# Two-layer transformer trunk: differential attention, windowed pooling, squared-ReLU MLPs

A Trainium2 kernel in raw Bass, and a series of changes to it. Each change is traced through the code, then its result is given.

Weights arrive in slabs of four pieces in `raw`; ScalarE rounds each piece into `w_hi` and VectorE (GpSimd for slab `MLP1`) subtracts to get `w_lo`, in two slots chosen by slab parity, so that `three` can form fp32-like products from high and low parts. Attention runs as a table-driven pipeline over steps: `FILL` places spare projection and output matmuls in banks 6 and 7, `TAKE` says when those banks are emptied, `SPLIT` says when a slab is split, and `TURNS` numbers the q, k, map and o transposes, which pass through bank 4. The two MLPs are loops over eight blocks of up and down matmuls, with a windowed pooling layer between them. Each engine has its own program, and counting semaphores such as `turned`, `w_lo_done`, `n_hi` and `y_added` order one against another.

## The inputs

The reference program's inputs, by name, type and shape:

~~~text
x: float32 [1, 512, 1024]
positions: int32 [1, 512]
norm_mix: float32 [2, 1024]
norm_mlp: float32 [2, 1024]
attn_w_qkv: float32 [1, 1024, 3072]
attn_w_o: float32 [1, 1024, 1024]
attn_q_gain: float32 [1, 64]
attn_k_gain: float32 [1, 64]
attn_lam_q1: float32 [1, 64]
attn_lam_k1: float32 [1, 64]
attn_lam_q2: float32 [1, 64]
attn_lam_k2: float32 [1, 64]
attn_sub_gain: float32 [1, 128]
pool_w: float32 [1, 4, 256, 256]
pool_scale: float32 [1, 1024]
mlp_w1: float32 [2, 1024, 4096]
mlp_w2: float32 [2, 4096, 1024]
~~~

## The kernel

This version passes the check below. Parts that the changes do not touch are left out, as marked.

~~~python
import math
from contextlib import ExitStack
import numpy as np
import concourse.bass as bass
from concourse import mybir
F32 = mybir.dt.float32
F32R = mybir.dt.float32r
I32 = mybir.dt.int32
ALU = mybir.AluOpType
ACT = mybir.ActivationFunctionType
AX = mybir.AxisListType
P = 128
D = 1024
S = 512
DFF = 4096
QK = 64
VD = 128
NH = D // VD
ROPE = QK // 4
HALF = ROPE // 2
THETA = 500000.0
WINDOWS = (2, 4, 8, 16)
NG = len(WINDOWS)
GW = D // NG
EPS = 1e-6
NC = D // P
NT = S // P
BANK = 512
SLAB = 8 * BANK
PIECE = SLAB // 4
FB = 512
NB = DFF // FB
CH = FB // P
FIRST = 2
LAMBDA_INIT = 0.8 - 0.6 * math.exp(-0.3 * 0)
PAD = max(WINDOWS) // 2
BW = P + 2 * PAD
STEPS = NH * NT
PROJ = ((0, 0), (1, 0), (2, 0), (0, 1), (1, 1), (2, 1))
AHEAD = 3
F_V, F_Y, F_END = 8, 12, 28
def y_filler(f):
    four, k = divmod(f - F_Y, 4)
    return ("w_o", "x")[k // 2], 2 * four + k % 2
def filler_steps():
    at = {(u // 2, u % 2): u * 11 // 16 for u in range(2 * F_V)}
    at |= {(F_V + u // 2, u % 2): 11 + u * 7 // 8 for u in range(2 * (F_Y - F_V))}
    w_o = ((18, 22), (20, 22), (24, 24), (25, 26), (27, 28), (28, 29), (31, 31), (32, 32))
    turned_x = (23, 23, 26, 27, 30, 30, 33, 33)
    for f in range(F_Y, F_END):
        what, c = y_filler(f)
        at |= {(f, u): w_o[c][u] if what == "w_o" else turned_x[c] for u in range(2)}
    return at
FILL = filler_steps()
TAKE = {f: FILL[f, 1] + 1 for f in range(F_END)}
TAKE |= {f: max(TAKE[f], TAKE[F_V - 1] + 2) for f in range(F_V, F_Y)}
SPLIT = {4: (0, 1, 2, 3), 5: (6, 7, 8, 9), 6: (11, 12, 13, 14), 7: (27, 28, 29, 30), 8: (34, 34, 35, 35)}
LAST = STEPS + 6
def turns():
    seq = [(-1, "q", 0), (-1, "k", 0)]
    for i in range(1, LAST):
        h, phase = divmod(i, NT)
        if 2 <= i < STEPS + 2:
            seq.append((i, "map", i - 2))
        if phase == 1 and h + 1 < NH:
            seq.append((i, "q", h + 1))
        if phase == 2 and h + 1 < NH:
            seq.append((i, "k", h + 1))
        if phase == 0 and 0 <= h - 2 < NH:
            seq.append((i, "o", h - 2))
    return seq
TURNS = turns()
TURN_NO = {(what, n): k for k, (_, what, n) in enumerate(TURNS)}
EXTRA = {step: (what, n) for step, what, n in TURNS if what != "map" and step >= 0}
WO0 = 6
MLP0 = WO0 + 2
POOLS = MLP0 + 2 * NB
MLP1 = POOLS + 1
MLP_SLAB = (MLP0, MLP1)
Y_MLP = (2 * NC, (2 + NB) * NC)
def build_trunk(nc, x, positions, norm_mix, norm_mlp, w_qkv, w_o, q_gain, k_gain, lam_q1, lam_k1,
                lam_q2, lam_k2, sub_gain, pool_w, pool_scale, w1, w2, out):
    ctx = ExitStack()
    with ctx:
        cursor = [-(-nc.sbuf_base // 32) * 32]
        def at(name, shape, dt, offset):
            return nc.alloc_sbuf_tensor_at("s_" + name, shape, dt, offset=offset)
        def size(shape):
            n = 4
            for k in shape[1:]:
                n *= k
            return -(-n // 32) * 32
        def sb(name, shape, dt=F32):
            t = at(name, shape, dt, cursor[0])
            cursor[0] += size(shape)
            return t
        def region(kbytes):
            base = cursor[0]
            cursor[0] += kbytes * 1024
            return base
        def inside(base, *wanted):
            made = []
            for name, shape, dt in wanted:
                made.append(at(name, shape, dt, base))
                base += size(shape)
            return made
        def sem(name):
            return ctx.enter_context(nc.semaphore(name))
# ... lines 109 to 183 left out
        bank = [ctx.enter_context(nc.psum_tensor(f"bank{k}", [P, BANK], F32)) for k in range(8)]
# ... lines 185 to 213 left out
        v_hi_done = sem("v_hi_done")
        v_lo_done = sem("v_lo_done")
        rope_reduced = sem("rope_reduced")
        rope_act = sem("rope_act")
        rope_ready = sem("rope_ready")
        lam_act = sem("lam_act")
        lam_exp = sem("lam_exp")
        scored = sem("scored")
        max_done = sem("max_done")
        exp_done = sem("exp_done")
        a_done = sem("a_done")
        turned = sem("turned")
        turn_kept = sem("turn_kept")
        turn_lo_done = sem("turn_lo_done")
        pv_done = sem("pv_done")
        o_kept = sem("o_kept")
        o_squared = sem("o_squared")
        o_v_done = sem("o_v_done")
        o_normed = sem("o_normed")
        y_ready = sem("y_ready")
        y_added = sem("y_added")
        n_hi = sem("n_hi")
        n_lo = sem("n_lo")
        n_squared = sem("n_squared")
        n_summed = sem("n_summed")
        n_stat = sem("n_stat")
        n_v = sem("n_v")
        n_r = sem("n_r")
        n_diag = sem("n_diag")
        n_spread = sem("n_spread")
        n_rbc = sem("n_rbc")
        h1_ready = sem("h1_ready")
        z_done = sem("z_done")
        zz_done = sem("zz_done")
        u_lo_done = sem("u_lo_done")
        zn_ready = sem("zn_ready")
        zn_hi_done = sem("zn_hi_done")
        zn_lo_done = sem("zn_lo_done")
        band_ready = sem("band_ready")
        pooled = sem("pooled")
        pool_added = sem("pool_added")
        out_turned = sem("out_turned")
        out_kept = sem("out_kept")
        dve_chain = sem("dve_chain")
        pool_chain = sem("pool_chain")
        def wait_used(eng, s):
# ... lines 260 to 265 left out
            elif s == POOLS:
                eng.wait_ge(zn_ready, NG)
            else:
                layer = int(s > POOLS)
                j, down = divmod(s - MLP_SLAB[layer], 2)
                if down:
                    eng.wait_ge(y_ready, Y_MLP[layer] + NC * (j + 1))
                else:
                    eng.wait_ge(h1_ready, CH * (NB * layer + j + 1))
        def f32(ap):
            return ap.bitcast(F32)
        def reach(t):
            b0, b1 = max(t * P - PAD, 0), min(t * P + P + PAD, S)
            c0 = b0 - (t * P - PAD)
            return b0, b1, slice(c0, c0 + b1 - b0)
        def turn_dst(what, n):
            if what == "map":
                return aT_hi[:, n % 2, :], aT_lo[:, n % 2, :]
            if what == "o":
                return oT[n][:, 0, :], oT[n][:, 1, :]
            return qkT_hi[n % 2][:, "qk".index(what), :], qkT_lo[n % 2][:, "qk".index(what), :]
        def piece(slab, k):
            if slab < WO0:
                n0 = PROJ[slab][0] * D + PROJ[slab][1] * BANK
                return w_qkv.rearrange("(c p) n -> p c n", p=P)[:, 2 * k:2 * k + 2, n0:n0 + BANK]
            if slab < MLP0:
                return w_o.rearrange("(c p) n -> p c n", p=P)[:, 4 * (slab - WO0) + k, :]
            assert slab == POOLS
            return pool_w[k].rearrange("(c p) n -> p c n", p=P)
        def w1_piece(layer, j, k):
            return w1[layer].rearrange("(c p) n -> p c n", p=P)[:, 2 * k:2 * k + 2, bass.ds(j * FB, FB)]
        def w2_piece(layer, j, k):
            return w2[layer].rearrange("(b k p) n -> p k b n", p=P, k=CH)[:, k, bass.ds(j, 1), :]
        block = ctx.enter_context(nc.Block())
        @block.sync
        def _(sp):
            xv = x.rearrange("a (t p) d -> p (a t) d", p=P)
            for t in range(NT):
                sp.dma_start(x_nat[:, t, :], xv[:, t, :]).then_inc(x_loaded[t], 16)
                sp.dma_start(raw[t][:].rearrange("p (a b) -> p a b", a=2), piece(0, t)).then_inc(raw_loaded[t], 16)
            def load(slab, k, src, width=PIECE):
                sp.wait_ge(w_lo_done, slab * 4 + (k - 3))
                dst = raw[k][:, 0:width]
                if len(src.shape) == 3:
                    dst = dst.rearrange("p (a b) -> p a b", a=src.shape[1])
                sp.dma_start(dst, src).then_inc(raw_loaded[k], 16)
            for s in range(1, MLP0):
                for k in range(4):
                    load(s, k, piece(s, k))
            wait_used(sp, WO0 - 1)
            for t in range(NT):
                sp.dma_start(x_again[:, t, :], xv[:, t, :]).then_inc(x_again_loaded[t], 16)
            for layer in range(2):
                base = MLP_SLAB[layer]
                if layer:
                    for k in range(4):
                        load(POOLS, k, piece(POOLS, k), 2 * GW)
                for k in range(4):
                    load(base, k, w1_piece(layer, 0, k))
                with sp.Fori(0, NB - 1) as j:
                    for k in range(4):
                        load(j * 2 + (base + 1), k, w2_piece(layer, j, k))
                    for k in range(4):
                        load(j * 2 + (base + 2), k, w1_piece(layer, j + 1, k))
                for k in range(4):
                    load(base + 2 * NB - 1, k, w2_piece(layer, NB - 1, k))
            ov = out.rearrange("a (t p) d -> p (a t) d", p=P)
            for c in range(NC):
                sp.wait_ge(out_kept, c + 1)
                sp.dma_start(ov[:, :, c * P:(c + 1) * P], onat[:, c % 4, :, :]).then_inc(stored[c % 4], 16)
            for k in range(4):
                sp.wait_ge(stored[k], 16 * (NC // 4))
        @block.gpsimd
        def _(pool):
            g = nc.gpsimd
            links = [0]
            def link(ins):
                links[0] += 1
                ins.then_inc(pool_chain, 1)
                pool.wait_ge(pool_chain, links[0])
# ... lines 346 to 354 left out
            T = [ropet[:, n, :] for n in range(16)]
            ang, whole, rem, low, turns_, part, cnt = T[4], T[5], T[6], T[7], T[8], T[9], T[10]
            MAGIC = 1.5 * 2.0 ** 23
            TWO_PI = 2.0 * math.pi
            LIMIT = 3.1415925
            def round_to(dst, src, scale=1.0):
                link(g.tensor_scalar(dst, src, scale, MAGIC, ALU.mult, ALU.add))
                link(g.tensor_scalar(dst, dst, -MAGIC, None, ALU.add))
            def split12(c):
                m, e = math.frexp(c)
                a = math.ldexp(round(m * 2 ** 12), e - 12)
                return a, float(np.float32(c - a))
            def axpy(dst, c, a, b, scaled=T[12]):
                link(g.tensor_scalar(scaled, a, c, None, ALU.mult))
                link(g.tensor_tensor(dst, scaled, b, ALU.add))
# ... lines 370 to 379 left out
            def fraction(dst, count, unit):
                frac = unit / TWO_PI
                c_a, c_b = split12(frac - round(frac))
                link(g.tensor_scalar(dst, count, c_a, None, ALU.mult))
                round_to(cnt, dst)
                link(g.tensor_tensor(dst, dst, cnt, ALU.subtract))
                axpy(dst, c_b, count, dst)
            def angle_turns():
                link(g.tensor_tensor(turns_, turns_, T[11], ALU.add))
                round_to(cnt, turns_)
                link(g.tensor_tensor(turns_, turns_, cnt, ALU.subtract))
            def less_turns(x_, count, scaled):
                round_to(count, x_, 1.0 / TWO_PI)
                for part_pi in split12(TWO_PI):
                    axpy(x_, -part_pi, count, x_, scaled)
# ... lines 395 to 420 left out
            def qk_square(n):
                pool.wait_ge(qk_copied, n + 1)
                if n >= 2:
                    pool.wait_ge(qk_v_done, n - 1)
                g.tensor_tensor(qsq[n % 2][:], qs[n % 4][:], qs[n % 4][:], ALU.mult).then_inc(qk_squared, 1)
            def qk_root(n):
                pool.wait_ge(qk_v_done, n + 1)
                if n >= 2:
                    pool.wait_ge(qk_ready, n - 1)
                g.tensor_tensor(qk_r[:, n % 2, :], qk_v[:, n % 2, :], minus_half[:], ALU.pow)\
                    .then_inc(qk_r_done, 1)
            def turn_lo(what, n):
                k = TURN_NO[what, n]
                hi, lo = turn_dst(what, n)
                pool.wait_ge(turn_kept, k + 1)
                g.tensor_tensor(lo, turn_raw[:, k % 2, :], f32(hi), ALU.subtract).then_inc(turn_lo_done, 1)
            qk_square(0)
            for n in range(1, 2 * NT):
# ... lines 439 to 468 left out
            def norm(m):
                for c in range(NC):
# ... lines 471 to 476 left out
                    if c >= 2:
                        pool.wait_ge(n_summed, (NC - 1) * m + c - 1)
                    g.tensor_tensor(nsum[:], first, nsq[:, c % 2, :], ALU.add).then_inc(n_summed, 1)
                pool.wait_ge(n_v, m + 1)
                g.tensor_tensor(st_r[:, 0:NT], st_v[:, 0:NT], minus_half[:, 0:NT], ALU.pow).then_inc(n_r, 1)
# ... lines 482 to 512 left out
            for k in range(4):
                pool.wait_ge(w_hi_done, 4 * MLP1 + k + 1)
                if k == 0:
                    pool.wait_ge(w_lo_done, 4 * MLP1)
                cols = slice(k * PIECE, (k + 1) * PIECE)
                g.tensor_tensor(w_lo[MLP1 % 2][:, cols], raw[k][:], f32(w_hi[MLP1 % 2][:, cols]), ALU.subtract)\
# ... lines 519 to 521 left out
        def _(act):
            a = nc.scalar
            act.dma_start(g_bc[:], norm_mix[0].partition_broadcast(P)).then_inc(small_loaded, 16)
            with nc.allow_non_contiguous_dma("positions, 2 KB"):
                act.dma_start(posi[:], positions.rearrange("a (t p) -> p (a t)", p=P)).then_inc(pos_loaded, 16)
            def split_hi(s, k, slot, width=PIECE, free=None):
                act.wait_ge(raw_loaded[k], s * 16 + 16)
                if free is not None:
                    free()
                else:
                    wait_used(act, s - 2)
                a.activation(w_hi[slot][:, k * width:(k + 1) * width], raw[k][:, 0:width], ACT.Copy)\
                    .then_inc(w_hi_done, 1)
            def input_squares(t):
                act.wait_ge(x_loaded[t], 16)
                a.activation(x_sq[:, t, :], x_nat[:, t, :], ACT.Square, accum_out=in_ss[:, t:t + 1])\
                    .then_inc(sq_done, 1)
            def h_hi(n):
                t, half = n // 2, n % 2
                act.wait_ge(hn_turned, n + 1)
                a.activation(hT_hi[:, 4 * half:4 * half + 4, t * P:(t + 1) * P],
                             bank[4 + n % 4][:].rearrange("p (c t) -> p c t", c=4), ACT.Copy)\
                    .then_inc(h_hi_done, 1)
# ... lines 545 to 551 left out
            with nc.allow_non_contiguous_dma("gains and lambda's vectors, a few KB"):
                for n, gain in enumerate((q_gain, k_gain)):
                    act.dma_start(rope_g[:, n, :], gain[0:ROPE].partition_broadcast(P)).then_inc(rope_loaded, 16)
                for n, lam in enumerate((lam_q1, lam_k1, lam_q2, lam_k2)):
                    act.dma_start(lam_in[:, n, :], lam.partition_broadcast(P)).then_inc(lam_loaded, 16)
            def qk_copy(n, src, tile):
                act.wait_ge(proj_done, tile + 1)
                if n >= 4:
                    act.wait_ge(qk_ready, n - 3)
                if n == 0:
                    act.wait_ge(r_done, 1)
                a.activation(qs[n % 4][:], src[:], ACT.Copy, scale=in_r[:, n % NT:n % NT + 1]).then_inc(qk_copied, 1)
            def v_hi_part(half, t, src, tile):
                act.wait_ge(proj_done, tile + 1)
                if half:
                    act.wait_ge(qk_ready, 4 * NT)
                a.activation(val[half][:, 0, t, :], src[:], ACT.Copy, scale=in_r[:, t:t + 1]).then_inc(v_hi_done, 1)
            def keep_turn(what, n):
                k = TURN_NO[what, n]
                hi, _ = turn_dst(what, n)
                act.wait_ge(turned, k + 1)
                scale = 1.0
                if what == "map":
                    if n >= 2:
                        act.wait_ge(pv_done, n - 1)
                elif what == "o":
                    scale = sub_col[:, 0:1]
                else:
                    if n >= 2:
                        act.wait_ge(scored, NT * (n - 1))
                    scale = qk_col[:, 0:1] if what == "q" else qk_col[:, 1:2]
                a.activation(hi, bank[4][:], ACT.Copy, scale=scale)
                if k >= 2:
                    act.wait_ge(turn_lo_done, k - 1)
                a.activation(turn_raw[:, k % 2, :], bank[4][:], ACT.Copy, scale=scale).then_inc(turn_kept, 1)
            act.wait_ge(rope_reduced, 1)
            a.activation(ropet[:, 2:4, :], ropet[:, 0:2, :], ACT.Sin).then_inc(rope_act, 1)
            for t in range(NT):
                split_hi(1, t, 1)
            for s in range(AHEAD):
                for t in range(NT):
                    if s == 2:
                        split_hi(3, t, 1)
                    tile = NT * s + t
                    if PROJ[s][0] < 2:
                        qk_copy(tile, bank[tile % 4], tile)
                    else:
                        v_hi_part(0, t, bank[tile % 4], tile)
                        if t == 1:
# ... lines 601 to 626 left out
            for i in range(LAST + 1):
                for f in range(F_Y, F_END):
                    what, c = y_filler(f)
                    if TAKE[f] == i and what == "w_o":
                        act.wait_ge(y_ready, c + 1)
                        a.activation(y_part[:, c, :], bank[6 + f % 2][:], ACT.Copy).then_inc(y_kept, 1)
                if 2 <= i < STEPS + 2:
                    keep_turn("map", i - 2)
# ... lines 635 to 647 left out
            def norm_tile(m, c):
                done, count = ((y_added, 2 * NC), (y_added, Y_MLP[1]), (pool_added, NC))[m]
                act.wait_ge(done, count - NC + c + 1)
                a.activation(hT_hi[:, c, :], xT[:, c, :], ACT.Copy, scale=gcol[:, m, c:c + 1]).then_inc(n_hi, 1)
                if m or c >= 2:
                    act.wait_ge(n_summed, (NC - 1) * m + (max(1, c - 2) if c >= 2 else 0))
                a.activation(nsq[:, c % 2, :], xT[:, c, :], ACT.Square).then_inc(n_squared, 1)
            for c in range(NC):
                norm_tile(0, c)
            def spread_copy(m):
                act.wait_ge(n_spread, m + 1)
                a.activation(r_bc[:], bank[6][:], ACT.Copy).then_inc(n_rbc, 1)
            def up_phase(s, slot, b, after_split=None):
                def split(f):
                    split_hi(s + 1, f, 1 - slot, free=lambda: act.wait_ge(y_ready, b * NC + Y_MLP[0]))
                if after_split is not None:
                    for f in range(CH):
                        split(f)
                    after_split()
                for f in range(CH):
                    if after_split is None:
                        split(f)
                    act.wait_ge(z_done, b * CH + (f + 1))
                    a.activation(uT_hi[:, f, :], z[:, f % 2, :], ACT.Square)
                    a.activation(zz[:, f % 2, :], z[:, f % 2, :], ACT.Square).then_inc(zz_done, 1)
            def down_phase(s, slot, b, width=PIECE):
                for k in range(4):
                    split_hi(s + 1, k, 1 - slot, width, free=lambda: act.wait_ge(h1_ready, b * CH + CH))
            for layer in range(2):
                base = MLP_SLAB[layer]
                slot = base % 2
                if layer:
                    for c in range(NC):
                        norm_tile(1, c)
                    def pool_hi(gi):
                        act.wait_ge(zn_ready, gi + 1)
                        if gi >= 2:
                            act.wait_ge(pooled, 2 * (gi - 1))
                        for t in range(NT):
                            a.activation(zn_hi[:, gi % 2, t, :], bank[2 * gi + t // 2][:, t % 2 * GW:(t % 2 + 1) * GW],
                                         ACT.Copy, scale=st_r[:, t:t + 1]).then_inc(zn_hi_done, 1)
                    split_hi(MLP1, 0, MLP1 % 2)
                    split_hi(MLP1, 1, MLP1 % 2)
                    act.wait_ge(n_r, 2)
                    pool_hi(0)
                    pool_hi(1)
                    split_hi(MLP1, 2, MLP1 % 2)
                    pool_hi(2)
                    norm_tile(2, 0)
# ... lines 697 to 707 left out
            for c in range(NC):
                act.wait_ge(out_turned, c + 1)
                if c >= 4:
                    act.wait_ge(stored[c % 4], 16 * (c // 4))
                a.activation(onat[:, c % 4, :, :], bank[c % 4][:].rearrange("p (t c) -> p t c", t=NT), ACT.Copy)\
                    .then_inc(out_kept, 1)
        @block.vector
        def _(dve):
            v = nc.vector
            links = [0]
            def link(ins):
                links[0] += 1
                ins.then_inc(dve_chain, 1)
                dve.wait_ge(dve_chain, links[0])
            v.memset(qk_col[:], 1.0).then_inc(cols_filled, 1)
            def input_gain(t):
                dve.wait_ge(x_loaded[t], 16)
                if t >= 2:
                    dve.wait_ge(hn_turned, 2 * (t - 1))
                v.tensor_tensor(hn[:, t % 2, :], x_nat[:, t, :], g_bc[:], ALU.mult).then_inc(hn_done, 1)
            def h_lo(n):
                t, half = n // 2, n % 2
                dve.wait_ge(h_hi_done, n + 1)
                dst = slice(4 * half, 4 * half + 4), slice(t * P, (t + 1) * P)
                v.tensor_tensor(hT_lo[:, dst[0], dst[1]], bank[4 + n % 4][:].rearrange("p (c t) -> p c t", c=4),
                                f32(hT_hi[:, dst[0], dst[1]]), ALU.subtract).then_inc(h_lo_done, 1)
            def split_lo(s, k, slot, width=PIECE):
                dve.wait_ge(w_hi_done, s * 4 + (k + 1))
                cols = slice(k * width, (k + 1) * width)
                v.tensor_tensor(w_lo[slot][:, cols], raw[k][:, 0:width], f32(w_hi[slot][:, cols]), ALU.subtract)\
                    .then_inc(w_lo_done, 1)
            dve.wait_ge(small_loaded, 16)
            input_gain(0)
            for t in range(NT):
                split_lo(0, t, 0)
                if t + 1 < NT:
                    input_gain(t + 1)
                h_lo(2 * t)
                h_lo(2 * t + 1)
            dve.wait_ge(sq_done, NT)
            v.tensor_scalar(in_v[:], in_ss[:], 1.0 / D, EPS, ALU.mult, ALU.add).then_inc(v_done, 1)
            def finish_columns():
                dve.wait_ge(lam_act, 1)
                link(v.tensor_tensor(neg_lam[:], lam_e[:, 1:2], lam_e[:, 0:1], ALU.subtract))
                link(v.tensor_scalar(neg_lam[:], neg_lam[:], -LAMBDA_INIT, None, ALU.add))
                dve.wait_ge(gains_loaded, 16 * 9)
                link(v.tensor_scalar(sub_col[:], sub_col[:], 1.0 - LAMBDA_INIT, None, ALU.mult))
                v.tensor_scalar(qk_col[:, 0:1], qk_col[:, 0:1], 1.0 / math.sqrt(QK), None, ALU.mult)\
                    .then_inc(cols_ready, 1)
            def qk_sum(n):
                dve.wait_ge(qk_squared, n + 1)
                if n >= 2:
                    dve.wait_ge(qk_r_done, n - 1)
                link(v.tensor_reduce(qk_ss[:, n % 2, :], qsq[n % 2][:].rearrange("p (g d) -> p g d", d=QK), AX.X, ALU.add))
                v.tensor_scalar(qk_v[:, n % 2, :], qk_ss[:, n % 2, :], 1.0 / QK, EPS, ALU.mult, ALU.add)\
                    .then_inc(qk_v_done, 1)
# ... lines 764 to 780 left out
            def v_lo_part(half, t, src):
                dve.wait_ge(v_hi_done, NT * half + t + 1)
                v.scalar_tensor_tensor(val[half][:, 1, t, :], src[:], in_r[:, t:t + 1], f32(val[half][:, 0, t, :]),
                                       ALU.mult, ALU.subtract)\
                    .then_inc(v_lo_done, 1)
            for t in range(NT):
                split_lo(1, t, 1)
            for s in range(AHEAD):
                for t in range(NT):
                    n = NT * s + t
                    if s == 2:
                        split_lo(3, t, 1)
                    if n < 2 * NT:
                        qk_sum(n)
                    if 1 <= n <= 2 * NT:
                        qk_norm(n - 1)
                    if s == 0:
                        split_lo(2, t, 0)
                    if n >= 2 * NT:
                        v_lo_part(0, t, bank[n % 4])
                if s == 0:
                    dve.wait_ge(lam_loaded, 16 * 4)
                    lam_sum = [v.tensor_tensor_reduce(out=lam_t[:, n, :], in0=lam_in[:, 2 * n, :],
                                                      in1=lam_in[:, 2 * n + 1, :], scale=1.0, scalar=0.0,
                                                      op0=ALU.mult, op1=ALU.add,
                                                      accum_out=lam_e[:, 2 + n:3 + n]) for n in range(2)]
                    lam_sum[1].then_inc(lam_exp, 1)
                if s == 1:
                    finish_columns()
            def maxima(i):
                dve.wait_ge(scored, i + 1)
                if i >= 2:
                    dve.wait_ge(exp_done, 2 * (i - 1))
                for m in range(2):
                    last = v.tensor_reduce(nmax[:, i % 2, m:m + 1], bank[2 * (i % 2) + m][:], AX.X, ALU.max,
                                           negate=True)
                last.then_inc(max_done, 1)
            def o_keep(n):
                h, pair = divmod(n, 2)
                dve.wait_ge(pv_done, 2 * n + 2)
                if h >= 2 and pair == 0:
                    dve.wait_ge(turned, TURN_NO["o", h - 2] + 1)
                v.tensor_reduce(oc[:, h % 2, 2 * pair * VD:(2 * pair + 2) * VD].rearrange("p (t d) -> p t d", t=2),
                                bank[5][:].rearrange("p (t m d) -> p t d m", t=2, m=2), AX.X, ALU.add)\
                    .then_inc(o_kept, 1)
            def combine(i):
# ... lines 827 to 832 left out
                v.scalar_tensor_tensor(probs[q][:, 0, :], probs[q][:, 1, :], mixc[:, q, :], probs[q][:, 0, :],
                                       ALU.mult, ALU.add).then_inc(a_done, 1)
            for i in range(LAST + 1):
                for f in range(F_V, F_Y):
# ... lines 837 to 851 left out
                if i >= 7 and (i - 7) % NT == 0:
# ... lines 853 to 855 left out
                    dve.wait_ge(o_squared, h + 1)
                    link(v.tensor_reduce(o_ss[:], osq[:].rearrange("p (t d) -> p t d", t=NT), AX.X, ALU.add))
                    link(v.tensor_tensor(o_sq[:], o_ss[:], o_sq[:], ALU.mult))
                    if h:
                        dve.wait_ge(o_normed, h)
                    v.tensor_scalar(o_v[:], o_sq[:], 1.0 / VD, EPS, ALU.mult, ALU.add).then_inc(o_v_done, 1)
                for f in range(F_V):
                    if TAKE[f] + 1 == i:
                        qk_sum(2 * NT + f)
                    if TAKE[f] + 2 == i:
                        qk_norm(2 * NT + f)
                for s, steps in SPLIT.items():
                    for k in range(4):
                        if steps[k] + 1 == i:
                            split_lo(s, k, s % 2)
            def add_y(t, c, src, old=None):
                old = xT if old is None else old
                dve.wait_ge(y_ready, t + 1)
                dve.wait_ge(y_added, t - (NC - 1))
                v.tensor_tensor(xT[:, c, :], old[:, c, :], src, ALU.add).then_inc(y_added, 1)
            def down_phase(s, slot, y0, width=PIECE, then="up"):
                for k in range(4):
                    if then != "end":
                        split_lo(s + 1, k, 1 - slot, width)
                    for c in (2 * k, 2 * k + 1):
                        add_y(y0 + c, c, bank[4 + c % 4][:])
                        if then == "pooling" and c:
                            norm_lo(1, c - 1)
                if then == "pooling":
                    norm_lo(1, NC - 1)
            def norm_lo(m, c):
                dve.wait_ge(n_hi, NC * m + c + 1)
                v.scalar_tensor_tensor(hT_lo[:, c, :], xT[:, c, :], gcol[:, m, c:c + 1], f32(hT_hi[:, c, :]),
                                       ALU.mult, ALU.subtract).then_inc(n_lo, 1)
            dve.wait_ge(pv_done, STEPS)
            for c in range(NC):
                add_y(NC + c, c, bank[c][:], y_part)
                if c:
                    norm_lo(0, c - 1)
            norm_lo(0, NC - 1)
            def norm_v(m):
                dve.wait_ge(n_stat, m + 1)
                v.tensor_scalar(st_v[:, 0:NT], bank[7][:, 0:NT], 1.0 / D, EPS, ALU.mult, ALU.add).then_inc(n_v, 1)
            def norm_diag(m, n):
                dve.wait_ge(n_r, m + 1)
                v.tensor_tensor(z[:, 0, :].rearrange("p (t q) -> p t q", t=NT),
                                ident[:].unsqueeze(1).to_broadcast([P, NT, P]),
                                st_r[:, 0:NT].unsqueeze(2).to_broadcast([P, NT, P]), ALU.mult).then_inc(n_diag, 1)
            def up_phase(s, slot, b, first=None):
                def hidden(f):
                    dve.wait_ge(h1_ready, b * CH + f + 1)
                    if first is not None and f >= 2:
                        dve.wait_ge(zz_done, b * CH + (f - 1))
                    v.scalar_tensor_tensor(z[:, f % 2, :], bank[f][:], 0.0, r_bc[:], ALU.max, ALU.mult)\
                        .then_inc(z_done, 1)
                def hidden_lo(f):
                    dve.wait_ge(zz_done, b * CH + (f + 1))
                    v.tensor_tensor(uT_lo[:, f, :], zz[:, f % 2, :], f32(uT_hi[:, f, :]), ALU.subtract)\
                        .then_inc(u_lo_done, 1)
                if first is None:
                    for f in range(CH):
                        split_lo(s + 1, f, 1 - slot)
                        hidden(f)
                        hidden_lo(f)
                else:
                    norm_v(first)
                    dve.wait_ge(w_lo_done, 4 * (s + 1))
                    split_lo(s + 1, 0, 1 - slot)
                    norm_diag(first, first // 2)
                    split_lo(s + 1, 1, 1 - slot)
                    dve.wait_ge(n_rbc, first // 2 + 1)
                    hidden(0)
                    split_lo(s + 1, 2, 1 - slot)
                    hidden(1)
                    hidden_lo(0)
                    split_lo(s + 1, 3, 1 - slot)
                    for f in range(2, CH):
                        hidden(f)
                        hidden_lo(f - 1)
                    hidden_lo(CH - 1)
            for layer in range(2):
                base = MLP_SLAB[layer]
                slot = base % 2
                if layer:
                    def pool_lo(gi):
                        for t in range(NT):
                            dve.wait_ge(zn_hi_done, NT * gi + (t | 1) + 1)
                            if gi >= 2:
                                dve.wait_ge(pooled, 2 * (gi - 1))
                            v.scalar_tensor_tensor(zn_lo[:, gi % 2, t, :],
                                                   bank[2 * gi + t // 2][:, t % 2 * GW:(t % 2 + 1) * GW],
                                                   st_r[:, t:t + 1], f32(zn_hi[:, gi % 2, t, :]),
                                                   ALU.mult, ALU.subtract).then_inc(zn_lo_done, 1)
                    def pool_add(c):
                        dve.wait_ge(pooled, c + 1)
                        v.scalar_tensor_tensor(xT[:, c, :], bank[c][:], gcol[:, 3, c:c + 1], xT[:, c, :],
                                               ALU.mult, ALU.add).then_inc(pool_added, 1)
                        if c:
                            norm_lo(2, c - 1)
                    norm_v(1)
                    dve.wait_ge(n_r, 2)
                    pool_lo(0)
                    pool_lo(1)
                    pool_add(0)
                    pool_add(1)
                    pool_lo(2)
                    pool_add(2)
                    pool_lo(3)
                    for c in range(3, NC):
                        pool_add(c)
                    norm_lo(2, NC - 1)
                up_phase(base, slot, NB * layer, first=2 * layer)
                with dve.Fori(0, NB - 1) as j:
                    down_phase(j * 2 + (base + 1), 1 - slot, j * NC + Y_MLP[layer])
                    up_phase(j * 2 + (base + 2), slot, j + (NB * layer + 1))
                down_phase(base + 2 * NB - 1, 1 - slot, Y_MLP[layer] + NC * (NB - 1), 2 * GW,
                           "end" if layer else "pooling")
        @block.tensor
        def _(pe):
            def mm(o, lhsT, rhs, start=False, stop=False, **kw):
                return nc.tensor.matmul(o, lhsT, rhs, start=start, stop=stop, **kw)
            def three(o, lh, ll, rh, rl_, start, stop):
                mm(o, lh, rh, start=start)
                mm(o, lh, rl_)
                return mm(o, ll, rh, stop=stop)
            pe.wait_ge(consts, 3)
            def turn_hn(t):
                pe.wait_ge(hn_done, t + 1)
                for half in range(2):
# ... lines 985 to 987 left out
                    for c in range(4):
                        last = nc.tensor.transpose(bank[4 + n % 4][:, c * P:(c + 1) * P],
                                                   hn[:, t % 2, (4 * half + c) * P:(4 * half + c + 1) * P], ident[:])
                    last.then_inc(hn_turned, 1)
            def project(tile, dst, pieces=range(4)):
                s, t = divmod(tile, NT)
                hi, lo = w_hi[s % 2], w_lo[s % 2]
                for c in range(2 * pieces[0], 2 * pieces[-1] + 2):
                    if t == 0 and c % 2 == 0:
# ... lines 997 to 1068 left out
            def filler(f, half):
                dst = bank[6 + f % 2]
                if half == 0:
# ... lines 1072 to 1074 left out
                    elif F_V <= g < F_Y:
                        pe.wait_ge(v_lo_done, NT + g - F_V + 1)
                    elif g >= F_Y:
                        what, c = y_filler(g)
                        pe.wait_ge(y_kept if what == "w_o" else y_added, c + 1)
                what, c = ("projection", 0) if f < F_Y else y_filler(f)
                if f < F_Y:
# ... lines 1082 to 1111 left out
            for i in range(LAST):
# ... lines 1113 to 1117 left out
                if i == STEPS + 1:
                    pe.wait_ge(exp_done, 2 * (STEPS - 1))
                    w_o_rest((0, 1), (0, 1))
                if i == STEPS + 2:
                    pe.wait_ge(exp_done, 2 * STEPS)
                    w_o_rest((2, 3), (0, 1))
                if 2 <= i < STEPS + 2:
# ... lines 1125 to 1137 left out
                if i in EXTRA and i >= STEPS:
                    turn(*EXTRA[i])
            def down(slot, y0, rhs_hi, rhs_lo, first_w, rhs_wait, last_pairs=None):
                for pair in range(NC // 2):
                    for ks in ((0, 1, 2), (3,)):
                        if ks[0] == 3 and last_pairs is not None:
                            last_pairs(pair)
                        for c in (2 * pair, 2 * pair + 1):
                            if ks[0] == 0:
                                if not isinstance(y0, int) or y0 + c >= 4:
                                    pe.wait_ge(y_added, y0 + (c - 3))
                            for k in ks:
                                if pair == 0 and c == 0:
# ... lines 1151 to 1157 left out
            def up_part(slot, f, c):
                cols = slice(c * FB + f * P, c * FB + (f + 1) * P)
                last = three(bank[f][:], w_hi[slot][:, cols], w_lo[slot][:, cols], hT_hi[:, c, :], hT_lo[:, c, :],
                             c == 0, c == NC - 1)
                if c == NC - 1:
                    last.then_inc(h1_ready, 1)
            def up(slot, b, first_w):
                for f in range(CH):
                    pe.wait_ge(z_done, b * CH + (f - 3))
                    for c in range(NC):
                        if f == 0 and c % 2 == 0:
                            pe.wait_ge(w_lo_done, first_w + (c // 2 + 1))
                        up_part(slot, f, c)
# ... lines 1171 to 1179 left out
            def first_rest(layer, slot):
                stat(2 * layer)
                rest = [(f, c) for f in range(FIRST, CH) for c in range(NC)]
                for n, (f, c) in enumerate(rest):
                    if n == NC // 2:
                        spread(layer)
                    up_part(slot, f, c)
# ... lines 1187 to 1192 left out
            def stat(m):
                pe.wait_ge(n_summed, (NC - 1) * (m + 1))
                for t in range(NT):
                    last = mm(bank[7][:, t:t + 1], nsum[:, t * P:(t + 1) * P], ones[:, 0:1], start=True, stop=True)
                last.then_inc(n_stat, 1)
            def spread(n):
                pe.wait_ge(n_diag, n + 1)
                mm(bank[6][:], ones[:], z[:, 0, :], start=True, stop=True).then_inc(n_spread, 1)
            def turn_out(pair):
                if pair == 0:
                    pe.wait_ge(z_done, 2 * NB * CH)
                    return
                for c in (2 * pair - 2, 2 * pair - 1):
                    pe.wait_ge(y_added, Y_MLP[1] + NC * (NB - 1) + c + 1)
                    if c >= 4:
                        pe.wait_ge(out_kept, c - 3)
# ... lines 1209 to 1211 left out
            for layer in range(2):
                base = MLP_SLAB[layer]
                slot = base % 2
                if layer:
# ... lines 1216 to 1229 left out
                    def windows(c):
# ... lines 1231 to 1241 left out
                        last.then_inc(pooled, 1)
                    pe.wait_ge(z_done, NB * CH)
                    pool_map(0, range(NT)).then_inc(zn_ready, 1)
                    pool_map(1, range(NT)).then_inc(zn_ready, 1)
                    pe.wait_ge(y_added, Y_MLP[1])
                    stat(1)
                    pool_map(2, range(NT)).then_inc(zn_ready, 1)
# ... lines 1249 to 1260 left out
                with pe.Fori(0, NB - 1) as j:
                    down(1 - slot, j * NC + Y_MLP[layer], lambda k: uT_hi[:, k, :], lambda k: uT_lo[:, k, :],
                         j * 8 + 4 * (base + 1),
                         lambda k: pe.wait_ge(u_lo_done, j * CH + (NB * CH * layer + k + 1)))
                    up(slot, j + (NB * layer + 1), j * 8 + 4 * (base + 2))
                down(1 - slot, NC * (NB - 1) + Y_MLP[layer], lambda k: uT_hi[:, k, :], lambda k: uT_lo[:, k, :],
                     4 * (base + 2 * NB - 1),
                     lambda k: pe.wait_ge(u_lo_done, CH * (NB - 1) + NB * CH * layer + k + 1),
                     turn_out if layer else None)
            turn_out(NC // 2)
_INS = ["x", "positions", "norm_mix", "norm_mlp", "attn_w_qkv", "attn_w_o", "attn_q_gain", "attn_k_gain",
        "attn_lam_q1", "attn_lam_k1", "attn_lam_q2", "attn_lam_k2", "attn_sub_gain", "pool_w", "pool_scale",
        "mlp_w1", "mlp_w2"]
_ONE_LAYER = {"attn_w_qkv", "attn_w_o", "attn_q_gain", "attn_k_gain", "attn_lam_q1", "attn_lam_k1",
              "attn_lam_q2", "attn_lam_k2", "attn_sub_gain", "pool_w", "pool_scale"}
def kernel(**inputs):
# ... lines 1277 to 1280 left out
    for name in _INS:
        a = np.ascontiguousarray(inputs[name])
        arrays[f"in_{name}"] = a
        ap = nc.dram_tensor(f"in_{name}", a.shape, mybir.dt.from_np(a.dtype), kind="ExternalInput").ap()
        args.append(ap[0] if name in _ONE_LAYER else ap)
    args.append(nc.dram_tensor("out", (1, S, D), F32, kind="ExternalOutput").ap())
# ... lines 1287 to 1290 left out
~~~

## The check

Each version is built for the chip and then run in the instruction-level simulator with its race detector on. The run must end, and the outputs must be finite and agree with the reference within bounds. A version can fail by a data race (a PSUM bank conflict among them), a semaphore race, a deadlock, NaN or inf, wrong values, a read of memory that it has not written, or a refusal by the build. The simulator fills memory that was never written with NaN and refuses most reads of bytes that still belong to an earlier tile.

## Change 1, to the kernel above

~~~diff
--- before.py
+++ after.py
@@ -879,9 +879,9 @@
                         split_lo(s + 1, k, 1 - slot, width)
                     for c in (2 * k, 2 * k + 1):
                         add_y(y0 + c, c, bank[4 + c % 4][:])
-                        if then == "pooling" and c:
+                        if width != PIECE and c:
                             norm_lo(1, c - 1)
-                if then == "pooling":
+                if width != PIECE:
                     norm_lo(1, NC - 1)
             def norm_lo(m, c):
                 dve.wait_ge(n_hi, NC * m + c + 1)
@@ -898,8 +898,7 @@
                 v.tensor_scalar(st_v[:, 0:NT], bank[7][:, 0:NT], 1.0 / D, EPS, ALU.mult, ALU.add).then_inc(n_v, 1)
             def norm_diag(m, n):
                 dve.wait_ge(n_r, m + 1)
-                v.tensor_tensor(z[:, 0, :].rearrange("p (t q) -> p t q", t=NT),
-                                ident[:].unsqueeze(1).to_broadcast([P, NT, P]),
+                v.tensor_tensor(z[:, 0, :].rearrange("p (t q) -> p t q", t=NT), ident[:].unsqueeze(1).to_broadcast([P, NT, P]),
                                 st_r[:, 0:NT].unsqueeze(2).to_broadcast([P, NT, P]), ALU.mult).then_inc(n_diag, 1)
             def up_phase(s, slot, b, first=None):
                 def hidden(f):
~~~

The change makes the vector engine's `down_phase` run `norm_lo(1, ...)` when `width != PIECE` rather than when `then == "pooling"`, and joins two lines of `norm_diag`. Two things are to be checked: whether the new condition selects only calls after which `hT_lo` is to be rewritten for norm 1, and whether every `norm_lo` read of `xT` is ordered after `add_y`'s write by the wait on `n_hi`.

The calls of `down_phase` inside `Fori` keep `width=PIECE`, 1024. The call after each layer's loop passes `2 * GW`, 512, with `then` equal to `"pooling"` in layer 0 and `"end"` in layer 1. `width != PIECE` is true for both, so layer 1's last block also runs `norm_lo(1, ...)`, where no norm 1 follows.

`norm_lo(1, c)` waits for `n_hi` at 9 + c. In layer 0 `norm_tile(1, c)` gives that count after `y_added` reaches 73 + c, which `add_y(72 + c, ...)` supplies. In layer 1 the count is stale, since `norm_lo(2, NC - 1)` already saw 24. There `add_y` number 136 waits for `y_added` at 129, writes `xT[:, 0, :]` and makes the count 137. Number 137 waits for 130, then `norm_lo(1, 0)` waits for `n_hi` at 9 and reads `xT[:, 0, :]`; VectorE does not wait for 137 before that read.

The Trainium skill's VectorE page denies that the DRAIN after every VectorE op fences a same-engine read, though one intervening op removed the staleness it measured. The product lands in `hT_lo` after the last `up_part`, so a chip need not show harm; the detector's rule is broken.

Verdict: it fails with a data race.

Result: the version failed with a data race.

~~~text
RaceCondition: Single-core race (core 0)
READ(s_xT_57) without proper synchronization with prior op WRITE(s_xT_57) which is DVE instruction #860, but this READ is only synchronized with DVE instructions through #859.
Prior Instruction I-3522 : DVE TensorTensor wait:S[y_added]>=129 out=[dt.float32@s_xT_57_set:[[4096, 128], [1, 512]]] in=[dt.float32@s_xT_57_set:[[4096, 128], [1, 512]], dt.float32@bank4_set:[[512, 128], [1, 512]]] op=AluOpType.add  update:S[y_added]++1
[cut]
~~~

## Change 2, to the kernel above

This one passes the check and is taken as given; a later change starts from it.

~~~diff
--- before.py
+++ after.py
@@ -43,7 +43,7 @@
     four, k = divmod(f - F_Y, 4)
     return ("w_o", "x")[k // 2], 2 * four + k % 2
 def filler_steps():
-    at = {(u // 2, u % 2): u * 11 // 16 for u in range(2 * F_V)}
+    at = {(u // 2, u % 2): u * 10 // 16 for u in range(2 * F_V)}
     at |= {(F_V + u // 2, u % 2): 11 + u * 7 // 8 for u in range(2 * (F_Y - F_V))}
     w_o = ((18, 22), (20, 22), (24, 24), (25, 26), (27, 28), (28, 29), (31, 31), (32, 32))
     turned_x = (23, 23, 26, 27, 30, 30, 33, 33)
@@ -54,13 +54,13 @@
 FILL = filler_steps()
 TAKE = {f: FILL[f, 1] + 1 for f in range(F_END)}
 TAKE |= {f: max(TAKE[f], TAKE[F_V - 1] + 2) for f in range(F_V, F_Y)}
-SPLIT = {4: (0, 1, 2, 3), 5: (6, 7, 8, 9), 6: (11, 12, 13, 14), 7: (27, 28, 29, 30), 8: (34, 34, 35, 35)}
+SPLIT = {4: (0, 1, 2, 3), 5: (6, 7, 8, 9), 6: (11, 12, 13, 14), 7: (19, 21, 23, 25), 8: (34, 34, 35, 35)}
 LAST = STEPS + 6
 def turns():
     seq = [(-1, "q", 0), (-1, "k", 0)]
-    for i in range(1, LAST):
+    for i in range(2, LAST):
         h, phase = divmod(i, NT)
-        if 2 <= i < STEPS + 2:
+        if i - 2 < STEPS:
             seq.append((i, "map", i - 2))
         if phase == 1 and h + 1 < NH:
             seq.append((i, "q", h + 1))
@@ -68,6 +68,7 @@
             seq.append((i, "k", h + 1))
         if phase == 0 and 0 <= h - 2 < NH:
             seq.append((i, "o", h - 2))
+    seq.insert(2, (1, "q", 1))
     return seq
 TURNS = turns()
 TURN_NO = {(what, n): k for k, (_, what, n) in enumerate(TURNS)}
@@ -76,8 +77,9 @@
 MLP0 = WO0 + 2
 POOLS = MLP0 + 2 * NB
 MLP1 = POOLS + 1
+NSLAB = MLP1 + 2 * NB
 MLP_SLAB = (MLP0, MLP1)
-Y_MLP = (2 * NC, (2 + NB) * NC)
+Y_MLP = (16, 16 + 8 * NB)
 def build_trunk(nc, x, positions, norm_mix, norm_mlp, w_qkv, w_o, q_gain, k_gain, lam_q1, lam_k1,
                 lam_q2, lam_k2, sub_gain, pool_w, pool_scale, w1, w2, out):
     ctx = ExitStack()
@@ -223,12 +225,14 @@
         exp_done = sem("exp_done")
         a_done = sem("a_done")
         turned = sem("turned")
+        turn_hi_done = sem("turn_hi_done")
         turn_kept = sem("turn_kept")
         turn_lo_done = sem("turn_lo_done")
         pv_done = sem("pv_done")
         o_kept = sem("o_kept")
         o_squared = sem("o_squared")
         o_v_done = sem("o_v_done")
+        o_r_done = sem("o_r_done")
         o_normed = sem("o_normed")
         y_ready = sem("y_ready")
         y_added = sem("y_added")
@@ -244,6 +248,7 @@
         n_rbc = sem("n_rbc")
         h1_ready = sem("h1_ready")
         z_done = sem("z_done")
+        u_hi_done = sem("u_hi_done")
         zz_done = sem("zz_done")
         u_lo_done = sem("u_lo_done")
         zn_ready = sem("zn_ready")
@@ -580,7 +585,7 @@
                     if n >= 2:
                         act.wait_ge(scored, NT * (n - 1))
                     scale = qk_col[:, 0:1] if what == "q" else qk_col[:, 1:2]
-                a.activation(hi, bank[4][:], ACT.Copy, scale=scale)
+                a.activation(hi, bank[4][:], ACT.Copy, scale=scale).then_inc(turn_hi_done, 1)
                 if k >= 2:
                     act.wait_ge(turn_lo_done, k - 1)
                 a.activation(turn_raw[:, k % 2, :], bank[4][:], ACT.Copy, scale=scale).then_inc(turn_kept, 1)
@@ -800,9 +805,8 @@
                         v_lo_part(0, t, bank[n % 4])
                 if s == 0:
                     dve.wait_ge(lam_loaded, 16 * 4)
-                    lam_sum = [v.tensor_tensor_reduce(out=lam_t[:, n, :], in0=lam_in[:, 2 * n, :],
-                                                      in1=lam_in[:, 2 * n + 1, :], scale=1.0, scalar=0.0,
-                                                      op0=ALU.mult, op1=ALU.add,
+                    lam_sum = [v.tensor_tensor_reduce(out=lam_t[:, n, :], in0=lam_in[:, 2 * n, :], in1=lam_in[:, 2 * n + 1, :],
+                                                      scale=1.0, scalar=0.0, op0=ALU.mult, op1=ALU.add,
                                                       accum_out=lam_e[:, 2 + n:3 + n]) for n in range(2)]
                     lam_sum[1].then_inc(lam_exp, 1)
                 if s == 1:
@@ -873,15 +877,15 @@
                 dve.wait_ge(y_ready, t + 1)
                 dve.wait_ge(y_added, t - (NC - 1))
                 v.tensor_tensor(xT[:, c, :], old[:, c, :], src, ALU.add).then_inc(y_added, 1)
-            def down_phase(s, slot, y0, width=PIECE, then="up"):
+            def down_phase(s, slot, y0, width=PIECE, last=False):
                 for k in range(4):
-                    if then != "end":
+                    if not last:
                         split_lo(s + 1, k, 1 - slot, width)
                     for c in (2 * k, 2 * k + 1):
                         add_y(y0 + c, c, bank[4 + c % 4][:])
-                        if then == "pooling" and c:
+                        if width != PIECE and c:
                             norm_lo(1, c - 1)
-                if then == "pooling":
+                if width != PIECE:
                     norm_lo(1, NC - 1)
             def norm_lo(m, c):
                 dve.wait_ge(n_hi, NC * m + c + 1)
@@ -898,8 +902,7 @@
                 v.tensor_scalar(st_v[:, 0:NT], bank[7][:, 0:NT], 1.0 / D, EPS, ALU.mult, ALU.add).then_inc(n_v, 1)
             def norm_diag(m, n):
                 dve.wait_ge(n_r, m + 1)
-                v.tensor_tensor(z[:, 0, :].rearrange("p (t q) -> p t q", t=NT),
-                                ident[:].unsqueeze(1).to_broadcast([P, NT, P]),
+                v.tensor_tensor(z[:, 0, :].rearrange("p (t q) -> p t q", t=NT), ident[:].unsqueeze(1).to_broadcast([P, NT, P]),
                                 st_r[:, 0:NT].unsqueeze(2).to_broadcast([P, NT, P]), ALU.mult).then_inc(n_diag, 1)
             def up_phase(s, slot, b, first=None):
                 def hidden(f):
@@ -961,15 +964,15 @@
                     pool_lo(2)
                     pool_add(2)
                     pool_lo(3)
-                    for c in range(3, NC):
+                    pool_add(3)
+                    for c in range(4, NC):
                         pool_add(c)
                     norm_lo(2, NC - 1)
                 up_phase(base, slot, NB * layer, first=2 * layer)
                 with dve.Fori(0, NB - 1) as j:
                     down_phase(j * 2 + (base + 1), 1 - slot, j * NC + Y_MLP[layer])
                     up_phase(j * 2 + (base + 2), slot, j + (NB * layer + 1))
-                down_phase(base + 2 * NB - 1, 1 - slot, Y_MLP[layer] + NC * (NB - 1), 2 * GW,
-                           "end" if layer else "pooling")
+                down_phase(base + 2 * NB - 1, 1 - slot, Y_MLP[layer] + NC * (NB - 1), PIECE if layer else 2 * GW, last=layer == 1)
         @block.tensor
         def _(pe):
             def mm(o, lhsT, rhs, start=False, stop=False, **kw):
~~~

## Change 3, on top of change 2

This one passes the check and is taken as given; some later changes start from it.

~~~diff
--- before.py
+++ after.py
@@ -673,7 +673,7 @@
                     if after_split is None:
                         split(f)
                     act.wait_ge(z_done, b * CH + (f + 1))
-                    a.activation(uT_hi[:, f, :], z[:, f % 2, :], ACT.Square)
+                    a.activation(uT_hi[:, f, :], z[:, f % 2, :], ACT.Square).then_inc(u_hi_done, 1)
                     a.activation(zz[:, f % 2, :], z[:, f % 2, :], ACT.Square).then_inc(zz_done, 1)
             def down_phase(s, slot, b, width=PIECE):
                 for k in range(4):
@@ -737,7 +737,10 @@
                 v.tensor_tensor(hT_lo[:, dst[0], dst[1]], bank[4 + n % 4][:].rearrange("p (c t) -> p c t", c=4),
                                 f32(hT_hi[:, dst[0], dst[1]]), ALU.subtract).then_inc(h_lo_done, 1)
             def split_lo(s, k, slot, width=PIECE):
-                dve.wait_ge(w_hi_done, s * 4 + (k + 1))
+                if isinstance(s, int):
+                    dve.wait_ge(w_hi_done, 4 * s + k + 1)
+                else:
+                    dve.wait_ge(w_hi_done, s * 4 + (k + 1))
                 cols = slice(k * width, (k + 1) * width)
                 v.tensor_tensor(w_lo[slot][:, cols], raw[k][:, 0:width], f32(w_hi[slot][:, cols]), ALU.subtract)\
                     .then_inc(w_lo_done, 1)
~~~

## Change 4, on top of change 3

~~~diff
--- before.py
+++ after.py
@@ -43,7 +43,7 @@
     four, k = divmod(f - F_Y, 4)
     return ("w_o", "x")[k // 2], 2 * four + k % 2
 def filler_steps():
-    at = {(u // 2, u % 2): u * 10 // 16 for u in range(2 * F_V)}
+    at = {(u // 2, u % 2): u * 11 // 16 for u in range(2 * F_V)}
     at |= {(F_V + u // 2, u % 2): 11 + u * 7 // 8 for u in range(2 * (F_Y - F_V))}
     w_o = ((18, 22), (20, 22), (24, 24), (25, 26), (27, 28), (28, 29), (31, 31), (32, 32))
     turned_x = (23, 23, 26, 27, 30, 30, 33, 33)
@@ -585,7 +585,7 @@
                     if n >= 2:
                         act.wait_ge(scored, NT * (n - 1))
                     scale = qk_col[:, 0:1] if what == "q" else qk_col[:, 1:2]
-                a.activation(hi, bank[4][:], ACT.Copy, scale=scale).then_inc(turn_hi_done, 1)
+                a.activation(hi, bank[4][:], ACT.Copy, scale=scale)
                 if k >= 2:
                     act.wait_ge(turn_lo_done, k - 1)
                 a.activation(turn_raw[:, k % 2, :], bank[4][:], ACT.Copy, scale=scale).then_inc(turn_kept, 1)
~~~

The change sets the first `F_V` fillers' steps to `u * 11 // 16` and drops the `turn_hi_done` increment from the first activation in `keep_turn`. Two things are to be checked: whether every reader of `hi` is ordered after its write by `turn_kept` or `turn_lo_done` without `turn_hi_done`, and whether the `FILL` and `TAKE` steps leave each engine's waits satisfiable alongside `SPLIT[7]` at steps 19 to 25.

`keep_turn` issues two activations from bank 4: one into `hi`, one into `turn_raw[:, k % 2, :]`. The dropped increment sat on the first; `turn_kept` stays on the second. The ScalarE queue is strict FIFO by the Trainium skill's PSUM page, so `turn_kept` at k + 1 covers both writes. `turn_lo` waits for that count, reads `f32(hi)`, writes `lo` and raises `turn_lo_done`; `three` uses `lo` as well as `hi`, and no diff has added a wait on `turn_hi_done`. Between the activations ScalarE waits for `turn_lo_done` at k - 1, which turn k - 2 gave from its own `turn_kept`, so no circle forms.

The first eight fillers now end at 0, 2, 3, 4, 6, 7, 8, 10. Takes of fillers 0 to 11 fall at 1, 3, 4, 5, 7, 8, 9, 11, 13, 14, 16, 18, and the banks are next written at 2, 4, 5, 6, 8, 9, 11, 12, 14, 16, 18, 20, always later. Slab 4 is last read at 10 and slab 6 is split from 11; slab 5 is last read at 17 and `SPLIT[7]` runs from 19 to 25. These filler steps are the base kernel's, so of the tables only `SPLIT[7]` differs from it, and its splits wait on earlier steps.

Verdict: it passes the check.

Result: the version passed the check.

## Change 5, on top of change 3

~~~diff
--- before.py
+++ after.py
@@ -43,7 +43,7 @@
     four, k = divmod(f - F_Y, 4)
     return ("w_o", "x")[k // 2], 2 * four + k % 2
 def filler_steps():
-    at = {(u // 2, u % 2): u * 10 // 16 for u in range(2 * F_V)}
+    at = {(u // 2, u % 2): u * 11 // 16 for u in range(2 * F_V)}
     at |= {(F_V + u // 2, u % 2): 11 + u * 7 // 8 for u in range(2 * (F_Y - F_V))}
     w_o = ((18, 22), (20, 22), (24, 24), (25, 26), (27, 28), (28, 29), (31, 31), (32, 32))
     turned_x = (23, 23, 26, 27, 30, 30, 33, 33)
@@ -54,7 +54,7 @@
 FILL = filler_steps()
 TAKE = {f: FILL[f, 1] + 1 for f in range(F_END)}
 TAKE |= {f: max(TAKE[f], TAKE[F_V - 1] + 2) for f in range(F_V, F_Y)}
-SPLIT = {4: (0, 1, 2, 3), 5: (6, 7, 8, 9), 6: (11, 12, 13, 14), 7: (19, 21, 23, 25), 8: (34, 34, 35, 35)}
+SPLIT = {4: (0, 1, 2, 3), 5: (6, 7, 8, 9), 6: (11, 12, 13, 14), 7: (27, 28, 29, 30), 8: (34, 34, 35, 35)}
 LAST = STEPS + 6
 def turns():
     seq = [(-1, "q", 0), (-1, "k", 0)]
~~~

The change sets the first `F_V` fillers' steps to `u * 11 // 16` and moves the splits of slab 7 to steps 27 to 30. Two things are to be checked: whether slab 7's pieces in `w_hi[1]` and `w_lo[1]` are ready for the `w_o_rest` calls that read them, and whether `TAKE` places the `val[1]` copies where their wait on `qk_ready` can be met.

`piece(7, k)` loads row block 4 + k of `w_o`, which meet `oT[4]` to `oT[7]`. `TURNS` places the "o" turns of heads 0 to 3 at steps 8, 12, 16, 20 and head 4's at 24. The first `w_o` filler is accumulated at 18 and 22, when no head past 3 has been turned; their rows are slab 6, whose low parts come at steps 12 to 15. Slab 7's high parts are now at 27 to 30 and its low parts, one step later, end at 31. The printed `w_o_rest` calls begin at `i == STEPS + 1`, which is 33, so slab 7 is split in time. Its slot was last read by filler 11 at step 17.

Filler 7 ends at 15 * 11 // 16 = 10, so `TAKE[7]` is 11. VectorE runs `qk_sum(15)` at 12 and `qk_norm(15)` at 13, which completes the 16 of `qk_ready`. `TAKE[8]` is max(12, 13) = 13, where `v_hi_part` waits for that 16. The chain of `qk_copy`, `qk_square`, `qk_sum` and `qk_root` waits on no `v_hi_done`, and these tables are again those of the kernel above, which passes, so ScalarE's wait at step 13 is met, before filler 10 reuses the bank at 14.

Verdict: it passes the check.

Result: the version passed the check.

## Change 6, to the kernel above

~~~diff
--- before.py
+++ after.py
@@ -54,13 +54,13 @@
 FILL = filler_steps()
 TAKE = {f: FILL[f, 1] + 1 for f in range(F_END)}
 TAKE |= {f: max(TAKE[f], TAKE[F_V - 1] + 2) for f in range(F_V, F_Y)}
-SPLIT = {4: (0, 1, 2, 3), 5: (6, 7, 8, 9), 6: (11, 12, 13, 14), 7: (27, 28, 29, 30), 8: (34, 34, 35, 35)}
+SPLIT = {4: (0, 1, 2, 3), 5: (6, 7, 8, 9), 6: (11, 12, 13, 14), 7: (19, 21, 23, 25), 8: (34, 34, 35, 35)}
 LAST = STEPS + 6
 def turns():
     seq = [(-1, "q", 0), (-1, "k", 0)]
-    for i in range(1, LAST):
+    for i in range(2, LAST):
         h, phase = divmod(i, NT)
-        if 2 <= i < STEPS + 2:
+        if i - 2 < STEPS:
             seq.append((i, "map", i - 2))
         if phase == 1 and h + 1 < NH:
             seq.append((i, "q", h + 1))
~~~

The change moves the splits of slab 7 to steps 19, 21, 23 and 25, starts the loop in `turns` at step 2, and rewrites its map condition. Two things are to be checked: whether slab 5's last reads of `w_hi[1]` and `w_lo[1]` precede slab 7's splits, and whether `TURNS` and `EXTRA` hold a `"q"` and a `"k"` turn for every head whose scores are computed.

Slab 5 is read by fillers 8 to 11, and `11 + u * 7 // 8` puts the last half at step 17. `SPLIT[7]` now begins at 19, and `split_hi(7, ...)`, given no `free`, also calls `wait_used(act, s - 2)` for slab 5. The raw pieces are loaded once `w_lo_done` reaches 25 + k, given by slab 6's low parts at steps 12 to 15. The earlier splits are in order.

At `i` = 1, `divmod(1, NT)` is (0, 1), and the old loop appended `(1, "q", 1)`. A loop from 2 never does; the map condition selects the same 32 steps. `TURNS` has 55 entries and `EXTRA` has no key 1, while `(2, "k", 1)` remains. `TURN_NO` closes over the gap for all engines alike, so no count hangs.

By `turn_dst`, head 1's q turn would write `qkT_hi[1][:, 0, :]`. The next q turn there is `("q", 3)` at step 9, and `keep_turn` holds it until `scored` reaches 8, the end of head 1's scores at steps 4 to 7. Those scores therefore read the q half of `qkT_hi[1]` before anything has been turned into it, so on a chip too head 1 would be computed from leftover bytes.

Verdict: it reads memory that it has not written, or goes out of bounds.

Result: the version read memory that it had not written, or went out of bounds.

~~~text
RuntimeError: Attempt to read data for sbuf tensor s_qkT1_hi_93 (id: 50) accessed memory that's potentially conflicting with
  - s_x_sq_97 (line 87, 
~~~
